# A change to a kernel

A Trainium2 kernel in Tile. Each change is traced through the code before it is run; then its result is given, and at the end why.

## The inputs

From the reference program:

~~~python
D_MODEL = 2048
BATCH = 1
SEQ = 256
DEPTH = 1
POOL_WIDTH = D_MODEL // 2
POOL_WINDOWS = (2, 4, 8, 16)
N_POOL_GROUPS = len(POOL_WINDOWS)
POOL_GROUP = POOL_WIDTH // N_POOL_GROUPS
N_Q_HEADS = 16
N_KV_HEADS = 4
GROUP = N_Q_HEADS // N_KV_HEADS
HEAD_DIM = D_MODEL // N_Q_HEADS
NSA_WIDTH = N_Q_HEADS * HEAD_DIM
KV_WIDTH = N_KV_HEADS * HEAD_DIM
CMP_BLOCK = 32
CMP_STRIDE = 16
CMP_HIDDEN = 2 * HEAD_DIM
SEL_BLOCK = 64
N_SEL = 16
WINDOW = 512
Q_BLOCK = 128
ROPE_THETA = 10000.0
EPS = 1e-6
NEG = -1e30
FORCE = 1e6
N_BRANCHES = 2
IN_SPLITS = (POOL_WIDTH, POOL_WIDTH, NSA_WIDTH, KV_WIDTH, KV_WIDTH, KV_WIDTH, KV_WIDTH,
             KV_WIDTH, KV_WIDTH, NSA_WIDTH, 3 * N_Q_HEADS)
D_IN = sum(IN_SPLITS)
kernel_name = "hybrid_pool_nsa_gated_block"
_drawn_inputs = setup_inputs
def setup_inputs(seed: int = 0) -> dict:
    key = jax.random.key(seed)
    ks = jax.random.split(key, 20)
    f32 = jnp.float32
    nrm = lambda k, shape, fan: jax.random.normal(k, shape, f32) * (fan ** -0.5)
    L = DEPTH
    return {
        "x": jax.random.normal(ks[0], (BATCH, SEQ, D_MODEL), f32),
        "norm_w": 1.0 + 0.05 * jax.random.normal(ks[1], (L, D_MODEL), f32),
        "w_in": nrm(ks[2], (L, D_MODEL, D_IN), D_MODEL),
        "pool_mix": nrm(ks[3], (L, N_POOL_GROUPS, POOL_GROUP, POOL_GROUP), POOL_GROUP),
        "pool_scale": 1.0 + 0.1 * jax.random.normal(ks[4], (L, POOL_WIDTH), f32),
        "cmp_pe_k": 0.1 * jax.random.normal(ks[5], (L, CMP_BLOCK, HEAD_DIM), f32),
        "cmp_w1_k": nrm(ks[6], (L, CMP_BLOCK, HEAD_DIM, CMP_HIDDEN), CMP_BLOCK * HEAD_DIM),
        "cmp_w2_k": nrm(ks[7], (L, CMP_HIDDEN, HEAD_DIM), CMP_HIDDEN),
        "cmp_pe_v": 0.1 * jax.random.normal(ks[8], (L, CMP_BLOCK, HEAD_DIM), f32),
        "cmp_w1_v": nrm(ks[9], (L, CMP_BLOCK, HEAD_DIM, CMP_HIDDEN), CMP_BLOCK * HEAD_DIM),
        "cmp_w2_v": nrm(ks[10], (L, CMP_HIDDEN, HEAD_DIM), CMP_HIDDEN),
        "w_pool_out": nrm(ks[11], (L, POOL_WIDTH, D_MODEL), POOL_WIDTH),
        "w_nsa_out": nrm(ks[12], (L, NSA_WIDTH, D_MODEL), NSA_WIDTH),
        "w_merge": nrm(ks[13], (L, D_MODEL, N_BRANCHES * D_MODEL), D_MODEL),
        "b_merge": 0.01 * jax.random.normal(ks[14], (L, N_BRANCHES * D_MODEL), f32),
        "w_out": nrm(ks[15], (L, D_MODEL, D_MODEL), D_MODEL),
        "final_norm_w": 1.0 + 0.05 * jax.random.normal(ks[16], (D_MODEL,), f32),
    }
def setup_inputs(seed=0):
    import zlib
    import numpy as np
    out = dict(_drawn_inputs(seed))
    spreads = {}
    factors = {'cmp_pe_k': 8.0,
     'cmp_w1_k': 3.357,
     'cmp_w2_k': 3.213,
     'cmp_pe_v': 7.552,
     'b_merge': 47.565}
    for name, (base, spread) in spreads.items():
        noise = np.random.default_rng([zlib.crc32(name.encode()), seed]).standard_normal(out[name].shape)
        drawn = base * np.exp(spread * noise) if base else spread * noise
        out[name] = __import__('jax').numpy.asarray(drawn.astype(out[name].dtype))
    for name, factor in factors.items():
        out[name] = (out[name] * factor).astype(out[name].dtype)
    return out
~~~

## The kernel

This version passes the check below. Parts that the changes do not touch are left out, as marked.

~~~python
import math
from collections import deque
import numpy as np
import concourse.bass as bass
import concourse.bacc as bacc
import concourse.tile as tile
from concourse import mybir
from concourse.bass_utils import run_bass_kernel_spmd
F32 = mybir.dt.float32
F32R = mybir.dt.float32r
AF = mybir.ActivationFunctionType
OP = mybir.AluOpType
AX = mybir.AxisListType
PSUM = bass.MemoryType.PSUM
D = 2048
S = 256
KT = D // 128
PW = 1024
NQ, NKV, GRP, HD = 16, 4, 4, 128
KVW = NKV * HD
CB, CS, CH = 32, 16, 256
NCMP = (S - CB) // CS + 1
WINDOWS = (2, 4, 8, 16)
EPS = 1e-6
NEG = -1e30
SCALE = HD ** -0.5
NBR = 3 * NQ
# ... lines 28 to 38 left out
PCOLS = list(range(U0, U0 + PW)) + list(range(GP0, GP0 + PW)) + list(range(GB0, GB0 + NBR))
PCH = [(0, 420), (420, 840), (840, 1260), (1260, 1680), (1680, 2096)]
CONST = {}
# ... lines 42 to 47 left out
NCONST = _off + (_off % 2)
NB = 1056
def tables():
    half = HD // 2
    inv = (10000.0 ** (-np.arange(half, dtype=np.float64) / half)).astype(np.float32)
    def rot(pos):
        ang = (pos.astype(np.float32)[:, None] * inv[None, :]).astype(np.float64)
        return np.cos(ang).astype(np.float32), np.sin(ang).astype(np.float32)
# ... lines 56 to 69 left out
    rows = np.arange(128)
# ... lines 71 to 90 left out
def chunk_block(w, cols):
    k = w.shape[0]
    b = np.asarray(w)[:, cols].reshape(k // 256, 2, 128, -1)
    return np.ascontiguousarray(b.transpose(0, 2, 1, 3)).reshape(-1)
class Unit:
    def __init__(self, n, mm=None, post=None):
        self.n, self.mm, self.post = n, mm, post
        self.off = 0
def plan():
    seq = [("p", i) for i in range(3)] + [("mix", 0)] + [("p", 3), ("p", 4)]
    seq += [("kc", 0), ("vc", 0), ("ks", 0), ("w1k", 0), ("kw", 0), ("vs", 0), ("w1v", 0), ("vw", 0)]
    for i in range(4):
        seq += [("gn", i), ("q", i)]
    for i in range(4):
        seq += [("m", i), ("po", i)]
    for i in range(4):
        seq += [("m", 4 + i), ("no", i)]
    seq += [("wo", i) for i in range(4)]
    return seq
KVCOL = {"kc": KC0, "vc": VC0, "ks": KS0, "kw": KW0, "vs": VS0, "vw": VW0}
def columns(kind, i):
    if kind == "p":
        return PCOLS[PCH[i][0]:PCH[i][1]]
    if kind in KVCOL:
        return slice(KVCOL[kind], KVCOL[kind] + KVW)
    if kind == "q":
        return slice(Q0 + i * 512, Q0 + i * 512 + 512)
    if kind == "gn":
        return slice(GN0 + i * 512, GN0 + i * 512 + 512)
    return slice(i * 512, i * 512 + 512)
def width(kind, i):
    return PCH[i][1] - PCH[i][0] if kind == "p" else 512
SOURCE = {"m": "w_merge", "po": "w_pool_out", "no": "w_nsa_out", "wo": "w_out"}
def pack_weights(a):
    out = []
    for kind, i in plan():
        if kind == "mix":
            m = a["pool_mix"].reshape(4, 2, 128, 256).transpose(2, 0, 1, 3).reshape(128, 2, 1024)
            out.append(np.ascontiguousarray(m.transpose(1, 0, 2)).reshape(-1))
        elif kind in ("w1k", "w1v"):
            w = a["cmp_w1_k" if kind == "w1k" else "cmp_w1_v"].reshape(2, 8, 2, 128, CH)
            out.append(np.ascontiguousarray(w.transpose(1, 3, 2, 0, 4)).reshape(-1))
        else:
            w = a[SOURCE.get(kind, "w_in")]
            out.append(chunk_block(w.reshape(w.shape[-2], w.shape[-1]), columns(kind, i)))
    return np.concatenate(out)
def body(nc, tc, d, out):
    wts, xT, xn, cst, bic, nwt, bmr, fnw = (d[k] for k in ("wts", "xT", "xn", "cst", "bic", "nwt", "bmr", "fnw"))
    sb = tc.alloc_tile_pool(name="sb", bufs=1)
    cp = tc.alloc_tile_pool(name="cp", bufs=1)
    pp = tc.alloc_tile_pool(name="pp", bufs=1, space=PSUM)
    def blk(dt, name, shape=None):
        t = sb.tile([128, NB], dt, tag="B", bufs=NBLK, name=name)
        return t
    def half(dt, name):
        return sb.tile([128, 512], dt, tag="H", bufs=NHALF, name=name)
    def small(cols, name, bufs=4):
        return sb.tile([128, cols], F32, tag=f"s{cols}", bufs=bufs, name=name)
    def psum(tag, name):
        return pp.tile([128, 512], F32, tag=tag, bufs={"P": 4, "S": 2, "T": 2}[tag], name=name)
    mm, act, dve, pool = nc.tensor.matmul, nc.scalar.activation, nc.vector, nc.gpsimd
    def split(hi, lo, src, scale=None, eng=None):
        if scale is None:
            act(hi, src, AF.Copy)
            (eng or dve).tensor_tensor(lo, src, hi.bitcast(F32), op=OP.subtract)
        else:
            act(hi, src, AF.Copy, scale=scale)
            dve.scalar_tensor_tensor(lo, src, scale, hi.bitcast(F32), op0=OP.mult, op1=OP.subtract)
    def mm3(o, ah, al, bh, bl, start, stop):
        mm(o, ah, bh, start=start, stop=False)
        mm(o, ah, bl, start=False, stop=False)
        mm(o, al, bh, start=False, stop=stop)
    nw = cp.tile([128, KT], F32, name="nw")
    nc.scalar.dma_start(nw, nwt)
    ct = cp.tile([128, NCONST], F32, name="ct")
    def C(name, *s):
        a, b = CONST[name]
        return ct[:, a:b]
    rstd = cp.tile([128, 2], F32, name="rstd")
    cosr = cp.tile([128, 2, 64], F32, name="cosr")
    sinr = cp.tile([128, 2, 2, 64], F32, name="sinr")
    gates = cp.tile([128, NQ, 2, 3], F32, name="gates")
    ss = cp.tile([128, 2, 2], F32, name="ss")
    ss2 = cp.tile([128, 2, 4], F32, name="ss2")
    lanes = {"a": deque(), "b": deque()}
    def later(lane, gen):
        lanes[lane].append(gen)
    def advance(only=None):
        for lane, qd in lanes.items():
            if only is not None and lane != only:
                continue
            if qd:
                try:
                    next(qd[0])
                except StopIteration:
                    qd.popleft()
    def rms(dst, parts, eps_n):
        k = dst.shape[1]
        v = small(2, "rv")[:, :k]
        r = small(2, "rr")[:, :k]
        t = small(2, "rt")[:, :k]
        dve.tensor_reduce(v, parts, axis=AX.X, op=OP.add)
        dve.tensor_scalar(v, v, 1.0 / D, EPS, op0=OP.mult, op1=OP.add)
        act(r, v, AF.Sqrt)
        dve.reciprocal(r, r)
        dve.tensor_tensor(t, r, r, op=OP.mult)
        dve.tensor_tensor(t, t, v, op=OP.mult)
        dve.tensor_scalar(t, t, -0.5, 1.5, op0=OP.mult, op1=OP.add)
        dve.tensor_tensor(dst, r, t, op=OP.mult)
    xh, xl = [], []
    def x_piece(j):
        st = half(F32, f"xs{j}")
        nc.sync.dma_start(st, xT[j])
        if j % 2 == 0:
            xh.append(blk(F32R, f"xh{j}"))
            xl.append(blk(F32R, f"xl{j}"))
        return st
    def x_split(j, st):
        for k in range(2):
            kt = 2 * j + k
            o = (kt % 4) * 256
            split(xh[kt // 4][:, o:o + 256], xl[kt // 4][:, o:o + 256], st[:, k * 256:k * 256 + 256],
                  scale=nw[:, kt:kt + 1])
    def xs(kt, tok):
        o = (kt % 4) * 256 + tok * 128
        return xh[kt // 4][:, o:o + 128], xl[kt // 4][:, o:o + 128]
    def norms():
        for tok in range(2):
            for hf in range(2):
                b = blk(F32, f"xn{tok}{hf}")
                nc.sync.dma_start(b[:, :1024], xn[tok * 128:tok * 128 + 128, hf * 1024:hf * 1024 + 1024])
                act(b[:, :1024], b[:, :1024], AF.Square, accum_out=ss[:, tok, hf:hf + 1])
        rms(rstd, ss, D)
        for tok in range(2):
            r = rstd[:, tok:tok + 1]
            dve.tensor_scalar(cosr[:, tok], C("cos")[:, tok * 64:tok * 64 + 64], r, None, op0=OP.mult)
            dve.tensor_scalar(sinr[:, tok].rearrange("p a b -> p (a b)"),
                              C("sin")[:, tok * 128:tok * 128 + 128], r, None, op0=OP.mult)
# ... lines 229 to 231 left out
    mixw = []
# ... lines 233 to 235 left out
    def evac_p(i, ps):
        c0, c1 = PCH[i]
        for tok in range(2):
# ... lines 239 to 253 left out
        if i == 2:
# ... lines 255 to 258 left out
    def pool_sums():
        b1 = blk(F32, "b1")
        b2 = blk(F32, "b2")
        nc.sync.dma_start(b1[:, :1024], bic[0])
        nc.sync.dma_start(b2[:, :512], bic[1][:, :512])
        r1 = blk(F32R, "r1")
        r2 = blk(F32R, "r2")
        ic = blk(F32, "ic")
        nc.sync.dma_start(ic[:, :1024], bic[2])
        yield
# ... lines 269 to 318 left out
    vstk = cp.tile([96, NKV, 128], F32R, name="vstk")
    def kth(h, a, b):
        return KTt[h][:, a:b], KTt[h][:, 528 + a:528 + b]
    def rope(ps, tok, name):
        a, b = half(F32, name + "a"), half(F32, name + "b")
        v = ps.rearrange("p (h e c) -> p h e c", h=4, e=2)
        bv = b.rearrange("p (h e c) -> p h e c", h=4, e=2)
        cb = cosr[:, tok][:, None, :].to_broadcast([128, 8, 64])
        dve.tensor_tensor(a.rearrange("p (h c) -> p h c", c=64), ps.rearrange("p (h c) -> p h c", c=64), cb, op=OP.mult)
        for e in range(2):
            sbv = sinr[:, tok, e][:, None, :].to_broadcast([128, 4, 64])
            dve.tensor_tensor(bv[:, :, e], v[:, :, 1 - e], sbv, op=OP.mult)
        pool.tensor_tensor(a, a, b, op=OP.add)
        return a
    def evac_ck(kind, ps):
        nat = []
        for tok in range(2):
# ... lines 336 to 338 left out
        later("a", comp_in(kind, nat))
    def comp_in(kind, nat):
        A = [blk(F32, f"{kind}A{i}") for i in range(2)]
        st = [blk(F32R, f"{kind}S{i}") for i in range(4)]
        cst_[kind] = st
        pe = C("pek" if kind == "kc" else "pev")
        for tok in range(2):
# ... lines 346 to 358 left out
        for w in range(2):
# ... lines 360 to 363 left out
            yield
    def mm_w1(kind, j, ps, hl):
        wh, wl = hl
        st = cst_["kc" if kind == "w1k" else "vc"]
        for k in range(2):
            r = 2 * j + k
            for w in range(2):
                s = st[w * 2 + r // 8][:, (r % 8) * 120:(r % 8) * 120 + 120]
                o = k * 512 + w * 256
                mm(ps[:120, :256], s, wh[:, o:o + 256], start=(r == 0 and w == 0), stop=False)
                mm(ps[:120, :256], s, wl[:, o:o + 256], start=False, stop=(r == 15 and w == 1))
    def comp_out(kind, ps):
        sfx = kind[-1]
        t = half(F32, f"c{sfx}o")
# ... lines 378 to 435 left out
    def evac_k(kind, ps):
        b = 0 if kind == "ks" else 1
        rot = [rope(ps[tok], tok, f"{kind}r{tok}") for tok in range(2)]
        later("a", keys(kind, b, rot))
    def keys(kind, b, rot):
        yield
        for tok in range(2):
            pt = psum("T", f"{kind}T{tok}")
            for h in range(4):
                nc.tensor.transpose(pt[:, h * 128:h * 128 + 128], rot[tok][:, h * 128:h * 128 + 128], C("ident"))
            a = 16 + tok * 256 + b * 128
            for h in range(4):
                hi, lo = kth(h, a, a + 128)
                split(hi, lo, pt[:, h * 128:h * 128 + 128])
            yield
    def evac_v(kind, ps):
        b = 0 if kind == "vs" else 1
        for tok in range(2):
            t = Vt[tok, b] = blk(F32R, f"V{tok}{b}")
            split(t[:, :512], t[:, 512:1024], ps[tok], scale=rstd[:, tok:tok + 1])
    qTt, gnT = {}, {}
    def evac_q(i, ps):
        rot = [rope(ps[tok], tok, f"q{i}r{tok}") for tok in range(2)]
        later("a", queries(i, rot))
    def queries(i, rot):
        yield
        qTt[i] = (blk(F32R, f"qh{i}"), blk(F32R, f"ql{i}"))
        for tok in range(2):
            pt = psum("T", f"qT{i}{tok}")
            for h in range(4):
                nc.tensor.transpose(pt[:, h * 128:h * 128 + 128], rot[tok][:, h * 128:h * 128 + 128], C("ident"))
            hi, lo = (x[:, :1024].rearrange("p (h t) -> p h t", h=4)[:, :, tok * 128:tok * 128 + 128] for x in qTt[i])
            split(hi, lo, pt.rearrange("p (h t) -> p h t", h=4))
            yield
        for pr in range(2):
            later("b", attend(i, pr))
    def evac_gn(i, ps):
        nat = []
        for tok in range(2):
            t = half(F32, f"gn{i}{tok}")
            act(t, ps[tok], AF.Silu, scale=rstd[:, tok:tok + 1])
            nat.append(t)
        later("a", gate_t(i, nat))
    def gate_t(i, nat):
        yield
        gnT[i] = blk(F32, f"gnT{i}")
        for tok in range(2):
            pt = psum("T", f"gT{i}{tok}")
            for h in range(4):
                nc.tensor.transpose(pt[:, h * 128:h * 128 + 128], nat[tok][:, h * 128:h * 128 + 128], C("ident"))
            act(gnT[i][:, :1024].rearrange("p (h t) -> p h t", h=4)[:, :, tok * 128:tok * 128 + 128],
                pt.rearrange("p (h t) -> p h t", h=4), AF.Copy)
            yield
    yTt = {}
    def attend(hk, pr):
        nm = f"{hk}{pr}"
# ... lines 492 to 497 left out
        Ss, cfs = {}, {}
        def scores(g):
            hd = pr * 2 + g
            Sg = Ss[g] = blk(F32, f"S{nm}{g}")
            for j, (tok, a, b, o, m) in enumerate(((0, 0, 272, 0, C("m0")), (1, 0, 272, 272, C("m1")),
                                                   (1, 272, 528, 544, C("m0")[:, 16:]))):
                ps = psum("S", f"S{nm}{g}{j}")[:, :b - a]
                qo = hd * 256 + tok * 128
                kh, kl = kth(hk, a, b)
                mm3(ps, qh[:, qo:qo + 128], ql[:, qo:qo + 128], kh, kl, True, True)
                dve.tensor_tensor(Sg[:, o:o + b - a], ps, m, op=OP.add)
        def probs(g):
# ... lines 510 to 523 left out
            cfs[g] = sm
        def part(Sg, i, b):
            if b == 0:
                return Sg[:, i * 272:i * 272 + 16]
# ... lines 528 to 530 left out
        def weigh(g):
            Sg, sm = Ss[g], cfs[g]
            dve.tensor_tensor(sm[:, 0:1], sm[:, 0:1], C("inval"), op=OP.add)
            dve.reciprocal(sm, sm)
            dve.tensor_tensor(sm, sm, gates[:, hk * 4 + pr * 2 + g].rearrange("p i b -> p (i b)"), op=OP.mult)
            for i in range(2):
                dve.tensor_scalar(Cv[:, i, :, g], part(Sg, i, 0)[:, None, :].to_broadcast([128, 3, 16]),
                                  sm[:, i * 3:i * 3 + 1], None, op0=OP.mult)
                for b in range(1, 3):
                    s = part(Sg, i, b)
                    dve.tensor_scalar(s, s, sm[:, i * 3 + b:i * 3 + b + 1], None, op0=OP.mult)
        def turn(g):
            Sg = Ss[g]
            p1 = psum("T", f"p1{nm}{g}")
            for k in range(4):
                nc.tensor.transpose(p1[:, k * 128:k * 128 + 128], Sg[:, 288 + k * 128:416 + k * 128], C("ident"))
            split(v1h[:, :, g], v1l[:, :, g], p1.rearrange("p (k q) -> p k q", k=4))
            p0 = psum("T", f"p0{nm}{g}")
            for k in range(2):
                nc.tensor.transpose(p0[:, k * 128:k * 128 + 128], Sg[:, 16 + k * 128:144 + k * 128], C("ident"))
            split(v0h[:, :, g], v0l[:, :, g], p0[:, :256].rearrange("p (k q) -> p k q", k=2))
        scores(0)
        yield
        probs(0)
        scores(1)
        yield
        weigh(0)
        probs(1)
        yield
        turn(0)
        weigh(1)
        yield
        turn(1)
# ... lines 564 to 571 left out
            dve.scalar_tensor_tensor(Pv[64:96, :, g], pcv[64:96], C("pair")[64:96, g:g + 1],
                                     Pv[64:96, :, g].bitcast(F32), op0=OP.mult, op1=OP.subtract)
        yield
        po = psum("S", f"po{nm}")
# ... lines 576 to 578 left out
        for i in range(2):
# ... lines 580 to 583 left out
            for k in range(n):
                V = Vt[k // 2, k % 2]
# ... lines 586 to 593 left out
        yield
    gm = {}
    merged = {}
    mh, ml = [], []
    def evac_m(i, ps):
        bb = half(F32, f"bb{i}")
        nc.sync.dma_start(bb, bmr[:, i * 512:i * 512 + 512].to_broadcast([128, 512]))
        for tok in range(2):
            t = gm[tok] = half(F32, f"gm{i}{tok}")
            dve.scalar_tensor_tensor(t, ps[tok], rstd[:, tok:tok + 1], bb, op0=OP.mult, op1=OP.add)
            act(t, t, AF.Sigmoid)
    def evac_po(i, ps):
        for tok in range(2):
            if i % 2 == 0:
                merged[tok, i // 2] = blk(F32, f"mg{tok}{i}")
            dve.tensor_tensor(merged[tok, i // 2][:, (i % 2) * 512:(i % 2) * 512 + 512], ps[tok], gm[tok], op=OP.mult)
    def evac_no(i, ps):
        for tok in range(2):
            t = gm[tok]
            m = merged[tok, i // 2][:, (i % 2) * 512:(i % 2) * 512 + 512]
            dve.tensor_tensor(t, ps[tok], t, op=OP.mult)
            pool.tensor_tensor(m, m, t, op=OP.add)
        later("a", merge_t(i))
    def merge_t(i):
        if i < 3:
            yield
        mh.append(blk(F32R, f"mh{i}"))
        ml.append(blk(F32R, f"ml{i}"))
        for tok in range(2):
            m = merged[tok, i // 2]
            pt = psum("T", f"mT{i}{tok}")
            for h in range(4):
                o = (i % 2) * 512 + h * 128
                nc.tensor.transpose(pt[:, h * 128:h * 128 + 128], m[:, o:o + 128], C("ident"))
            hi, lo = (x[i][:, :1024].rearrange("p (h t) -> p h t", h=4)[:, :, tok * 128:tok * 128 + 128] for x in (mh, ml))
            split(hi, lo, pt.rearrange("p (h t) -> p h t", h=4))
            if i < 3:
                yield
    fn = []
    ot = {}
    def evac_wo(i, tok, ps):
        if not fn:
            for k in range(2):
                f = blk(F32, f"fn{k}")
                nc.sync.dma_start(f[:, :1024], fnw[:, k * 1024:k * 1024 + 1024].to_broadcast([128, 1024]))
                fn.append(f)
        xr = half(F32, f"xr{i}{tok}")
        nc.sync.dma_start(xr, xn[tok * 128:tok * 128 + 128, i * 512:i * 512 + 512])
        if i % 2 == 0:
            ot[tok, i // 2] = blk(F32, f"ot{tok}{i}")
        o = ot[tok, i // 2][:, (i % 2) * 512:(i % 2) * 512 + 512]
        dve.tensor_tensor(xr, ps, xr, op=OP.add)
        act(o, xr, AF.Square, accum_out=ss2[:, tok, i:i + 1])
        f = fn[i // 2][:, (i % 2) * 512:(i % 2) * 512 + 512]
        (pool if i < 3 else dve).tensor_tensor(o, xr, f, op=OP.mult)
    def finish(tok):
        r = small(1, f"fr{tok}")
        rms(r, ss2[:, tok:tok + 1], D)
        for k in range(2):
            o = ot[tok, k][:, :1024]
            if k == 0:
                act(o, o, AF.Copy, scale=r)
            else:
                dve.tensor_scalar(o, o, r, None, op0=OP.mult)
            nc.sync.dma_start(out[tok * 128:tok * 128 + 128, k * 1024:k * 1024 + 1024], o)
    def act_of(kind, kt, tok):
        if kind == "po":
            h, l, k = yph[kt // 4], ypl[kt // 4], kt % 4
        elif kind == "no":
            (h, l), k = yTt[kt // 4], kt % 4
        elif kind == "wo":
            h, l, k = mh[kt // 4], ml[kt // 4], kt % 4
        else:
            return xs(kt, tok)
        o = k * 256 + tok * 128
        return h[:, o:o + 128], l[:, o:o + 128]
    units = []
    tail = []
    def add_chunk(kind, i):
        w = width(kind, i)
        nk = 8 if kind == "po" else 16
        last = kind == "wo" and i == 3
        ps = {}
        def mm_tok(j, hl, tok):
            wh, wl = hl
            if tok not in ps:
                ps[tok] = psum("P", f"{kind}{i}{tok}")
            for k in range(2):
                kt = 2 * j + k
                ah, al = act_of(kind, kt, tok)
                mm3(ps[tok][:, :w], ah, al, wh[:, k * w:k * w + w], wl[:, k * w:k * w + w], kt == 0, kt == nk - 1)
        def mk(j):
            def f(hl):
                mm_tok(j, hl, 0)
                if last:
                    tail.append((mm_tok, j, hl))
                else:
                    mm_tok(j, hl, 1)
            return f
        def post():
            p = [ps[t][:, :w] for t in sorted(ps)]
            if kind == "p":
                evac_p(i, p)
            elif kind in ("kc", "vc"):
                evac_ck(kind, p)
            elif kind in ("ks", "kw"):
                evac_k(kind, p)
            elif kind in ("vs", "vw"):
                evac_v(kind, p)
            elif kind == "q":
                evac_q(i, p)
            elif kind == "gn":
                evac_gn(i, p)
            elif kind == "m":
                evac_m(i, p)
            elif kind == "po":
                evac_po(i, p)
            elif kind == "no":
                evac_no(i, p)
            elif last:
                evac_wo(i, 0, p[0])
                finish(0)
                for f, j, hl in tail:
                    f(j, hl, 1)
                evac_wo(i, 1, ps[1])
                finish(1)
            else:
                for tok in range(2):
                    evac_wo(i, tok, p[tok])
        for j in range(nk // 2):
            units.append(Unit(2 * w, mk(j), post if j == nk // 2 - 1 else None))
    for kind, i in plan():
        if kind == "mix":
            for j in range(2):
                units.append(Unit(1024, lambda hl: mixw.append(hl)))
        elif kind in ("w1k", "w1v"):
            box = {}
            def mk1(j, kind=kind, box=box):
                def f(hl):
                    if not box:
                        box["ps"] = psum("P", kind)
                    mm_w1(kind, j, box["ps"], hl)
                return f
            def post1(kind=kind, box=box):
                later("a", comp_out(kind, box["ps"]))
            for j in range(8):
                units.append(Unit(1024, mk1(j), post1 if j == 7 else None))
        else:
            add_chunk(kind, i)
    off = 0
    for u in units:
        u.off = off
        off += 128 * u.n
    N = len(units)
    raw, hl, xst = {}, {}, {}
    def load(s):
        if s >= N:
            return
        u = units[s]
        if s < 8:
            xst[s] = x_piece(s)
        raw[s] = blk(F32, f"w{s}")
        nc.sync.dma_start(raw[s][:, :u.n], wts[u.off:u.off + 128 * u.n].rearrange("(p n) -> p n", p=128))
    def cut(s):
        if s >= N:
            return
        u = units[s]
        if s < 8:
            x_split(s, xst.pop(s))
        h, l = blk(F32R, f"h{s}"), blk(F32R, f"l{s}")
        r = raw.pop(s)
        split(h[:, :u.n], l[:, :u.n], r[:, :u.n])
        hl[s] = (h, l)
    for s in range(AHEAD):
        load(s)
        if s == 2:
            nc.scalar.dma_start(ct, cst)
    for s in range(CUT):
        cut(s)
    for s in range(N):
# ... lines 774 to 777 left out
        if s == 5:
            norms()
# ... lines 780 to 782 left out
    sb_left = [q for q in lanes.values() if q]
    assert not sb_left, "work left over"
    for p in (pp, cp, sb):
        p.release()
NBLK = 46
NHALF = 8
AHEAD = 6
CUT = 2
def build():
    nc = bacc.Bacc("TRN2", target_bir_lowering=False, num_devices=1, dynamic_dma_scratch_size=1024)
    return nc
def kernel(**inputs):
# ... lines 795 to 806 left out
    cst = np.zeros((128, NCONST), np.float32)
# ... lines 808 to 811 left out
    bic = np.zeros((3, 128, 1024), np.float32)
    bic[0] = band[:, :, :256].reshape(128, 1024)
    bic[1, :, :512] = band[:, :, 256:].reshape(128, 512)
    bic[2] = t["icnt"]
# ... lines 816 to 820 left out
    d = {k: nc.dram_tensor(k, v.shape, F32, kind="ExternalInput").ap() for k, v in arrays.items()}
    out = nc.dram_tensor("out", (S, D), F32, kind="ExternalOutput").ap()
# ... lines 823 to 828 left out
~~~

## The check

Each version is built for the chip and then run in the instruction-level simulator with its race detector on. The run must end, and the outputs must be finite and agree with the reference within bounds. A version can fail by a data race, a semaphore race, a deadlock, NaN or inf, wrong values, a read of memory that it has not written, or a refusal by the build. The simulator fills memory that was never written with NaN and refuses most reads of bytes that still belong to an earlier tile. Tile gives a tile its slot at its first write; tiles of one tag take their slots in the order in which the code first writes them, while other ready work may be reordered; a deadlock over slots is found when the kernel is built.

## Change 1, to the kernel above

~~~diff
--- before.py
+++ after.py
@@ -88,24 +88,31 @@
     t["band"] = band.reshape(128, 1536)
     t["icnt"] = np.ascontiguousarray(np.broadcast_to(icnt.reshape(1, 1024), (128, 1024)))
     return t
-def chunk_block(w, cols):
-    k = w.shape[0]
-    b = np.asarray(w)[:, cols].reshape(k // 256, 2, 128, -1)
-    return np.ascontiguousarray(b.transpose(0, 2, 1, 3)).reshape(-1)
 class Unit:
-    def __init__(self, n, mm=None, post=None):
-        self.n, self.mm, self.post = n, mm, post
+    def __init__(self, n, mm=None, pre=None, post=None):
+        self.n, self.mm, self.pre, self.post = n, mm, pre, post
         self.off = 0
+def units_of(kind, i):
+    if kind == "mix":
+        return 2
+    return 4 if kind == "po" else 8
+def chunk(kind, i=0):
+    return [(kind, i, j) for j in range(units_of(kind, i))]
 def plan():
-    seq = [("p", i) for i in range(3)] + [("mix", 0)] + [("p", 3), ("p", 4)]
-    seq += [("kc", 0), ("vc", 0), ("ks", 0), ("w1k", 0), ("kw", 0), ("vs", 0), ("w1v", 0), ("vw", 0)]
+    seq = []
+    for c in (("p", 0), ("p", 1), ("p", 2), ("mix", 0), ("p", 3), ("p", 4), ("kc", 0), ("vc", 0)):
+        seq += chunk(*c)
+    for w, pair in (("w1k", ("ks", "kw")), ("w1v", ("vs", "vw"))):
+        big = chunk(pair[0]) + chunk(pair[1])
+        for j, u in enumerate(chunk(w)):
+            seq += big[2 * j:2 * j + 2] + [u]
     for i in range(4):
-        seq += [("gn", i), ("q", i)]
+        for kind in ("gn", "q", "m", "po"):
+            seq += chunk(kind, i)
+    for c in (("m", 4), ("m", 5), ("no", 0), ("no", 1), ("m", 6), ("no", 2), ("m", 7), ("no", 3)):
+        seq += chunk(*c)
     for i in range(4):
-        seq += [("m", i), ("po", i)]
-    for i in range(4):
-        seq += [("m", 4 + i), ("no", i)]
-    seq += [("wo", i) for i in range(4)]
+        seq += chunk("wo", i)
     return seq
 KVCOL = {"kc": KC0, "vc": VC0, "ks": KS0, "kw": KW0, "vs": VS0, "vw": VW0}
 def columns(kind, i):
@@ -122,18 +129,21 @@
     return PCH[i][1] - PCH[i][0] if kind == "p" else 512
 SOURCE = {"m": "w_merge", "po": "w_pool_out", "no": "w_nsa_out", "wo": "w_out"}
 def pack_weights(a):
-    out = []
-    for kind, i in plan():
+    packed = {}
+    for kind, i, j in plan():
+        if j:
+            continue
         if kind == "mix":
             m = a["pool_mix"].reshape(4, 2, 128, 256).transpose(2, 0, 1, 3).reshape(128, 2, 1024)
-            out.append(np.ascontiguousarray(m.transpose(1, 0, 2)).reshape(-1))
+            w = m.transpose(1, 0, 2)
         elif kind in ("w1k", "w1v"):
-            w = a["cmp_w1_k" if kind == "w1k" else "cmp_w1_v"].reshape(2, 8, 2, 128, CH)
-            out.append(np.ascontiguousarray(w.transpose(1, 3, 2, 0, 4)).reshape(-1))
+            w = a["cmp_w1_k" if kind == "w1k" else "cmp_w1_v"].reshape(2, 8, 2, 128, CH).transpose(1, 3, 2, 0, 4)
         else:
             w = a[SOURCE.get(kind, "w_in")]
-            out.append(chunk_block(w.reshape(w.shape[-2], w.shape[-1]), columns(kind, i)))
-    return np.concatenate(out)
+            w = w.reshape(w.shape[-2], w.shape[-1])[:, columns(kind, i)]
+            w = w.reshape(w.shape[0] // 256, 2, 128, -1).transpose(0, 2, 1, 3)
+        packed[kind, i] = np.ascontiguousarray(w).reshape(w.shape[0], -1)
+    return np.concatenate([packed[kind, i][j] for kind, i, j in plan()])
 def body(nc, tc, d, out):
     wts, xT, xn, cst, bic, nwt, bmr, fnw = (d[k] for k in ("wts", "xT", "xn", "cst", "bic", "nwt", "bmr", "fnw"))
     sb = tc.alloc_tile_pool(name="sb", bufs=1)
@@ -171,56 +181,61 @@
     sinr = cp.tile([128, 2, 2, 64], F32, name="sinr")
     gates = cp.tile([128, NQ, 2, 3], F32, name="gates")
     ss = cp.tile([128, 2, 2], F32, name="ss")
-    ss2 = cp.tile([128, 2, 4], F32, name="ss2")
-    lanes = {"a": deque(), "b": deque()}
+    ss2 = cp.tile([128, 2, 5], F32, name="ss2")
+    lanes = {k: deque() for k in "eacb"}
     def later(lane, gen):
         lanes[lane].append(gen)
-    def advance(only=None):
-        for lane, qd in lanes.items():
-            if only is not None and lane != only:
-                continue
+    def advance():
+        for qd in lanes.values():
             if qd:
                 try:
                     next(qd[0])
                 except StopIteration:
                     qd.popleft()
-    def rms(dst, parts, eps_n):
-        k = dst.shape[1]
-        v = small(2, "rv")[:, :k]
-        r = small(2, "rr")[:, :k]
-        t = small(2, "rt")[:, :k]
-        dve.tensor_reduce(v, parts, axis=AX.X, op=OP.add)
-        dve.tensor_scalar(v, v, 1.0 / D, EPS, op0=OP.mult, op1=OP.add)
+    def rsqrt(r, v):
+        t = small(2, "rt")[:, :v.shape[1]]
         act(r, v, AF.Sqrt)
         dve.reciprocal(r, r)
         dve.tensor_tensor(t, r, r, op=OP.mult)
         dve.tensor_tensor(t, t, v, op=OP.mult)
         dve.tensor_scalar(t, t, -0.5, 1.5, op0=OP.mult, op1=OP.add)
-        dve.tensor_tensor(dst, r, t, op=OP.mult)
+        dve.tensor_tensor(r, r, t, op=OP.mult)
     xh, xl = [], []
     def x_piece(j):
         st = half(F32, f"xs{j}")
-        nc.sync.dma_start(st, xT[j])
+        for o in range(0, 512, 256 if j == 0 else 512):
+            w = 256 if j == 0 else 512
+            nc.sync.dma_start(st[:, o:o + w], xT[j][:, o:o + w])
+            if j == 0:
+                unit_load(0, o // 256)
         if j % 2 == 0:
             xh.append(blk(F32R, f"xh{j}"))
             xl.append(blk(F32R, f"xl{j}"))
         return st
-    def x_split(j, st):
-        for k in range(2):
-            kt = 2 * j + k
-            o = (kt % 4) * 256
-            split(xh[kt // 4][:, o:o + 256], xl[kt // 4][:, o:o + 256], st[:, k * 256:k * 256 + 256],
-                  scale=nw[:, kt:kt + 1])
+    def x_split(j, st, k):
+        kt = 2 * j + k
+        o = (kt % 4) * 256
+        split(xh[kt // 4][:, o:o + 256], xl[kt // 4][:, o:o + 256], st[:, k * 256:k * 256 + 256],
+              scale=nw[:, kt:kt + 1])
     def xs(kt, tok):
         o = (kt % 4) * 256 + tok * 128
         return xh[kt // 4][:, o:o + 128], xl[kt // 4][:, o:o + 128]
+    xnt = []
+    def norm_load(k):
+        b = blk(F32, f"xn{k}")
+        nc.sync.dma_start(b[:, :1024], xn[k // 2 * 128:k // 2 * 128 + 128, k % 2 * 1024:k % 2 * 1024 + 1024])
+        xnt.append(b)
     def norms():
-        for tok in range(2):
-            for hf in range(2):
-                b = blk(F32, f"xn{tok}{hf}")
-                nc.sync.dma_start(b[:, :1024], xn[tok * 128:tok * 128 + 128, hf * 1024:hf * 1024 + 1024])
-                act(b[:, :1024], b[:, :1024], AF.Square, accum_out=ss[:, tok, hf:hf + 1])
-        rms(rstd, ss, D)
+        for k in range(4):
+            b = xnt[k][:, :1024]
+            act(b, b, AF.Square, accum_out=ss[:, k // 2, k % 2:k % 2 + 1])
+            if k < 3:
+                yield
+        xnt.clear()
+        v = small(2, "rv")
+        dve.tensor_reduce(v, ss, axis=AX.X, op=OP.add)
+        dve.tensor_scalar(v, v, 1.0 / D, EPS, op0=OP.mult, op1=OP.add)
+        rsqrt(rstd, v)
         for tok in range(2):
             r = rstd[:, tok:tok + 1]
             dve.tensor_scalar(cosr[:, tok], C("cos")[:, tok * 64:tok * 64 + 64], r, None, op0=OP.mult)
@@ -251,21 +266,23 @@
             if a < b:
                 act(gates[:, :, tok, :], ps[tok][:, a - c0:b - c0].rearrange("p (h b) -> p h b", b=3),
                     AF.Sigmoid, scale=r)
+            if tok == 0:
+                yield
         if i == 2:
             later("a", pool_sums())
         if i == 4:
             later("a", pool_mix())
     plh, pll = [], []
+    bt = []
+    def pool_load():
+        bt.extend(blk(F32, f"bt{k}") for k in range(3))
+        for k, w in enumerate((1024, 512, 1024)):
+            nc.sync.dma_start(bt[k][:, :w], bic[k][:, :w])
     def pool_sums():
-        b1 = blk(F32, "b1")
-        b2 = blk(F32, "b2")
-        nc.sync.dma_start(b1[:, :1024], bic[0])
-        nc.sync.dma_start(b2[:, :512], bic[1][:, :512])
+        b1, b2, ic = bt
+        bt.clear()
         r1 = blk(F32R, "r1")
         r2 = blk(F32R, "r2")
-        ic = blk(F32, "ic")
-        nc.sync.dma_start(ic[:, :1024], bic[2])
-        yield
         act(r1[:, :1024], b1[:, :1024], AF.Copy)
         act(r2[:, :512], b2[:, :512], AF.Copy)
         yield
@@ -336,7 +353,9 @@
             t = half(F32, f"{kind}n{tok}")
             act(t, ps[tok], AF.Copy, scale=rstd[:, tok:tok + 1])
             nat.append(t)
-        later("a", comp_in(kind, nat))
+            if tok == 0:
+                yield
+        later("c", comp_in(kind, nat))
     def comp_in(kind, nat):
         A = [blk(F32, f"{kind}A{i}") for i in range(2)]
         st = [blk(F32R, f"{kind}S{i}") for i in range(4)]
@@ -435,7 +454,11 @@
             yield
     def evac_k(kind, ps):
         b = 0 if kind == "ks" else 1
-        rot = [rope(ps[tok], tok, f"{kind}r{tok}") for tok in range(2)]
+        rot = []
+        for tok in range(2):
+            rot.append(rope(ps[tok], tok, f"{kind}r{tok}"))
+            if tok == 0:
+                yield
         later("a", keys(kind, b, rot))
     def keys(kind, b, rot):
         yield
@@ -453,9 +476,15 @@
         for tok in range(2):
             t = Vt[tok, b] = blk(F32R, f"V{tok}{b}")
             split(t[:, :512], t[:, 512:1024], ps[tok], scale=rstd[:, tok:tok + 1])
+            if tok == 0:
+                yield
     qTt, gnT = {}, {}
     def evac_q(i, ps):
-        rot = [rope(ps[tok], tok, f"q{i}r{tok}") for tok in range(2)]
+        rot = []
+        for tok in range(2):
+            rot.append(rope(ps[tok], tok, f"q{i}r{tok}"))
+            if tok == 0:
+                yield
         later("a", queries(i, rot))
     def queries(i, rot):
         yield
@@ -466,7 +495,8 @@
                 nc.tensor.transpose(pt[:, h * 128:h * 128 + 128], rot[tok][:, h * 128:h * 128 + 128], C("ident"))
             hi, lo = (x[:, :1024].rearrange("p (h t) -> p h t", h=4)[:, :, tok * 128:tok * 128 + 128] for x in qTt[i])
             split(hi, lo, pt.rearrange("p (h t) -> p h t", h=4))
-            yield
+            if tok == 0:
+                yield
         for pr in range(2):
             later("b", attend(i, pr))
     def evac_gn(i, ps):
@@ -475,6 +505,8 @@
             t = half(F32, f"gn{i}{tok}")
             act(t, ps[tok], AF.Silu, scale=rstd[:, tok:tok + 1])
             nat.append(t)
+            if tok == 0:
+                yield
         later("a", gate_t(i, nat))
     def gate_t(i, nat):
         yield
@@ -496,11 +528,14 @@
         v0h, v0l = (P0[:, a:a + 512].rearrange("p (k g q) -> p k g q", k=2, g=2) for a in (0, 512))
         qh, ql = qTt[hk]
         Ss, cfs = {}, {}
-        def scores(g):
+        SC = ((0, 0, 272, 0, C("m0")), (1, 0, 272, 272, C("m1")), (1, 272, 528, 544, C("m0")[:, 16:]))
+        def scores(g, js):
             hd = pr * 2 + g
-            Sg = Ss[g] = blk(F32, f"S{nm}{g}")
-            for j, (tok, a, b, o, m) in enumerate(((0, 0, 272, 0, C("m0")), (1, 0, 272, 272, C("m1")),
-                                                   (1, 272, 528, 544, C("m0")[:, 16:]))):
+            if g not in Ss:
+                Ss[g] = blk(F32, f"S{nm}{g}")
+            Sg = Ss[g]
+            for j in js:
+                tok, a, b, o, m = SC[j]
                 ps = psum("S", f"S{nm}{g}{j}")[:, :b - a]
                 qo = hd * 256 + tok * 128
                 kh, kl = kth(hk, a, b)
@@ -539,28 +574,39 @@
                 for b in range(1, 3):
                     s = part(Sg, i, b)
                     dve.tensor_scalar(s, s, sm[:, i * 3 + b:i * 3 + b + 1], None, op0=OP.mult)
-        def turn(g):
+        def turn1(g):
             Sg = Ss[g]
             p1 = psum("T", f"p1{nm}{g}")
             for k in range(4):
                 nc.tensor.transpose(p1[:, k * 128:k * 128 + 128], Sg[:, 288 + k * 128:416 + k * 128], C("ident"))
             split(v1h[:, :, g], v1l[:, :, g], p1.rearrange("p (k q) -> p k q", k=4))
+        def turn0(g):
+            Sg = Ss[g]
             p0 = psum("T", f"p0{nm}{g}")
             for k in range(2):
                 nc.tensor.transpose(p0[:, k * 128:k * 128 + 128], Sg[:, 16 + k * 128:144 + k * 128], C("ident"))
             split(v0h[:, :, g], v0l[:, :, g], p0[:, :256].rearrange("p (k q) -> p k q", k=2))
-        scores(0)
-        yield
+        scores(0, (0, 1))
+        yield
+        scores(0, (2,))
         probs(0)
-        scores(1)
-        yield
+        yield
+        scores(1, (0, 1))
         weigh(0)
+        yield
+        scores(1, (2,))
         probs(1)
         yield
-        turn(0)
+        turn1(0)
+        yield
+        turn0(0)
         weigh(1)
         yield
-        turn(1)
+        yield
+        turn1(1)
+        yield
+        turn0(1)
+        yield
         pc = psum("T", f"pc{nm}")
         for i in range(2):
             nc.tensor.transpose(pc[:96, i * 128:i * 128 + 128], Cn[:, i * 96:i * 96 + 96], C("ident"))
@@ -591,32 +637,43 @@
         cs = slice(pr * 512, pr * 512 + 512)
         dve.tensor_tensor(t, po, gnT[hk][:, cs], op=OP.mult)
         split(yTt[hk][0][:, cs], yTt[hk][1][:, cs], t, eng=pool)
-        yield
     gm = {}
     merged = {}
     mh, ml = [], []
+    bbt = {}
+    def load_bias(i):
+        bbt[i] = half(F32, f"bb{i}")
+        nc.sync.dma_start(bbt[i], bmr[:, i * 512:i * 512 + 512].to_broadcast([128, 512]))
     def evac_m(i, ps):
-        bb = half(F32, f"bb{i}")
-        nc.sync.dma_start(bb, bmr[:, i * 512:i * 512 + 512].to_broadcast([128, 512]))
-        for tok in range(2):
-            t = gm[tok] = half(F32, f"gm{i}{tok}")
+        bb = bbt.pop(i)
+        gm[i] = blk(F32, f"gm{i}")
+        for tok in range(2):
+            t = gm[i][:, tok * 512:tok * 512 + 512]
             dve.scalar_tensor_tensor(t, ps[tok], rstd[:, tok:tok + 1], bb, op0=OP.mult, op1=OP.add)
             act(t, t, AF.Sigmoid)
+            if tok == 0:
+                yield
     def evac_po(i, ps):
+        g = gm.pop(i)
         for tok in range(2):
             if i % 2 == 0:
                 merged[tok, i // 2] = blk(F32, f"mg{tok}{i}")
-            dve.tensor_tensor(merged[tok, i // 2][:, (i % 2) * 512:(i % 2) * 512 + 512], ps[tok], gm[tok], op=OP.mult)
+            dve.tensor_tensor(merged[tok, i // 2][:, (i % 2) * 512:(i % 2) * 512 + 512], ps[tok],
+                              g[:, tok * 512:tok * 512 + 512], op=OP.mult)
+            if tok == 0:
+                yield
     def evac_no(i, ps):
-        for tok in range(2):
-            t = gm[tok]
+        g = gm.pop(4 + i)
+        for tok in range(2):
+            t = g[:, tok * 512:tok * 512 + 512]
             m = merged[tok, i // 2][:, (i % 2) * 512:(i % 2) * 512 + 512]
             dve.tensor_tensor(t, ps[tok], t, op=OP.mult)
             pool.tensor_tensor(m, m, t, op=OP.add)
+            if tok == 0:
+                yield
         later("a", merge_t(i))
     def merge_t(i):
-        if i < 3:
-            yield
+        yield
         mh.append(blk(F32R, f"mh{i}"))
         ml.append(blk(F32R, f"ml{i}"))
         for tok in range(2):
@@ -627,35 +684,53 @@
                 nc.tensor.transpose(pt[:, h * 128:h * 128 + 128], m[:, o:o + 128], C("ident"))
             hi, lo = (x[i][:, :1024].rearrange("p (h t) -> p h t", h=4)[:, :, tok * 128:tok * 128 + 128] for x in (mh, ml))
             split(hi, lo, pt.rearrange("p (h t) -> p h t", h=4))
-            if i < 3:
+            if tok == 0:
                 yield
     fn = []
     ot = {}
-    def evac_wo(i, tok, ps):
+    xrt = {}
+    vs_ = {}
+    def load_res(i):
         if not fn:
+            act(small(1, "warm"), rstd[:, :1], AF.Sqrt)
             for k in range(2):
                 f = blk(F32, f"fn{k}")
                 nc.sync.dma_start(f[:, :1024], fnw[:, k * 1024:k * 1024 + 1024].to_broadcast([128, 1024]))
                 fn.append(f)
-        xr = half(F32, f"xr{i}{tok}")
-        nc.sync.dma_start(xr, xn[tok * 128:tok * 128 + 128, i * 512:i * 512 + 512])
-        if i % 2 == 0:
+        xrt[i] = blk(F32, f"xr{i}")
+        nc.sync.dma_start(xrt[i][:, :1024].rearrange("p (t c) -> p t c", t=2),
+                          xn.rearrange("(t p) c -> p t c", p=128)[:, :, i * 512:i * 512 + 512])
+    def residual(i, tok, ps, a, b, eng):
+        if (tok, i // 2) not in ot:
             ot[tok, i // 2] = blk(F32, f"ot{tok}{i}")
-        o = ot[tok, i // 2][:, (i % 2) * 512:(i % 2) * 512 + 512]
+        c = slice((i % 2) * 512 + a, (i % 2) * 512 + b)
+        o = ot[tok, i // 2][:, c]
+        xr = xrt[i][:, tok * 512 + a:tok * 512 + b]
+        k = 4 if a else i
         dve.tensor_tensor(xr, ps, xr, op=OP.add)
-        act(o, xr, AF.Square, accum_out=ss2[:, tok, i:i + 1])
-        f = fn[i // 2][:, (i % 2) * 512:(i % 2) * 512 + 512]
-        (pool if i < 3 else dve).tensor_tensor(o, xr, f, op=OP.mult)
-    def finish(tok):
-        r = small(1, f"fr{tok}")
-        rms(r, ss2[:, tok:tok + 1], D)
-        for k in range(2):
-            o = ot[tok, k][:, :1024]
-            if k == 0:
-                act(o, o, AF.Copy, scale=r)
-            else:
-                dve.tensor_scalar(o, o, r, None, op0=OP.mult)
-            nc.sync.dma_start(out[tok * 128:tok * 128 + 128, k * 1024:k * 1024 + 1024], o)
+        act(o, xr, AF.Square, accum_out=ss2[:, tok, k:k + 1])
+        eng.tensor_tensor(o, xr, fn[i // 2][:, c], op=OP.mult)
+    def evac_wo(i, ps):
+        for tok in range(2):
+            residual(i, tok, ps[tok], 0, 512, pool)
+            if tok == 0:
+                yield
+    def begin(tok, n):
+        v = vs_[tok] = small(1, f"fv{tok}")
+        dve.tensor_reduce(v, ss2[:, tok, :n], axis=AX.X, op=OP.add)
+        dve.tensor_scalar(v, v, 1.0 / D, EPS, op0=OP.mult, op1=OP.add)
+    def finish(tok, n):
+        v, r = vs_[tok], small(1, f"fr{tok}")
+        dve.tensor_scalar(v, ss2[:, tok, n:n + 1], 1.0 / D, v, op0=OP.mult, op1=OP.add)
+        rsqrt(r, v)
+        rows = slice(tok * 128, tok * 128 + 128)
+        o = ot[tok, 0][:, :1024]
+        dve.tensor_scalar(o, o, r, None, op0=OP.mult)
+        nc.sync.dma_start(out[rows, :1024], o)
+        o = ot[tok, 1][:, :1024]
+        act(o[:, :512], o[:, :512], AF.Copy, scale=r)
+        dve.tensor_scalar(o[:, 512:], o[:, 512:], r, None, op0=OP.mult)
+        nc.sync.dma_start(out[rows, 1024:], o)
     def act_of(kind, kt, tok):
         if kind == "po":
             h, l, k = yph[kt // 4], ypl[kt // 4], kt % 4
@@ -667,107 +742,119 @@
             return xs(kt, tok)
         o = k * 256 + tok * 128
         return h[:, o:o + 128], l[:, o:o + 128]
-    units = []
-    tail = []
-    def add_chunk(kind, i):
+    def chunk_units(kind, i):
         w = width(kind, i)
         nk = 8 if kind == "po" else 16
         last = kind == "wo" and i == 3
         ps = {}
-        def mm_tok(j, hl, tok):
+        held = []
+        def mm_tok(j, hl, k, tok, a=0, b=w):
             wh, wl = hl
-            if tok not in ps:
-                ps[tok] = psum("P", f"{kind}{i}{tok}")
-            for k in range(2):
-                kt = 2 * j + k
-                ah, al = act_of(kind, kt, tok)
-                mm3(ps[tok][:, :w], ah, al, wh[:, k * w:k * w + w], wl[:, k * w:k * w + w], kt == 0, kt == nk - 1)
+            if (tok, a) not in ps:
+                ps[tok, a] = psum("P", f"{kind}{i}{tok}{a}")
+            kt = 2 * j + k
+            ah, al = act_of(kind, kt, tok)
+            mm3(ps[tok, a][:, :b - a], ah, al, wh[:, k * w + a:k * w + b], wl[:, k * w + a:k * w + b],
+                kt == 0, kt == nk - 1)
         def mk(j):
             def f(hl):
-                mm_tok(j, hl, 0)
+                for k in range(2):
+                    for tok in range(1 if last else 2):
+                        mm_tok(j, hl, k, tok)
                 if last:
-                    tail.append((mm_tok, j, hl))
-                else:
-                    mm_tok(j, hl, 1)
+                    held.append((j, hl))
+            return f
+        evac = {"p": evac_p, "q": evac_q, "gn": evac_gn, "m": evac_m, "po": evac_po, "no": evac_no, "wo": evac_wo}
+        def post():
+            if last:
+                begin(0, 3)
+                residual(3, 0, ps[0, 0], 0, 512, dve)
+                finish(0, 3)
+                for a in (0, 256):
+                    for j, hl in held:
+                        for k in range(2):
+                            mm_tok(j, hl, k, 1, a, a + 256)
+                    residual(3, 1, ps[1, a][:, :256], a, a + 256, dve)
+                    if a == 0:
+                        begin(1, 4)
+                finish(1, 4)
+                return
+            p = [ps[t, 0][:, :w] for t in range(2)]
+            if kind in evac:
+                later("e", evac[kind](i, p))
+            else:
+                later("e", (evac_ck if kind in ("kc", "vc") else evac_k if kind in ("ks", "kw") else evac_v)(kind, p))
+        pre = {"m": load_bias, "wo": load_res}.get(kind)
+        n = units_of(kind, i)
+        return [Unit(2 * w, mk(j), pre if j == 2 else None, post if j == n - 1 else None) for j in range(n)]
+    def w1_units(kind):
+        box = []
+        def mk(j):
+            def f(hl):
+                if not box:
+                    box.append(psum("S", kind))
+                mm_w1(kind, j, box[0], hl)
             return f
         def post():
-            p = [ps[t][:, :w] for t in sorted(ps)]
-            if kind == "p":
-                evac_p(i, p)
-            elif kind in ("kc", "vc"):
-                evac_ck(kind, p)
-            elif kind in ("ks", "kw"):
-                evac_k(kind, p)
-            elif kind in ("vs", "vw"):
-                evac_v(kind, p)
-            elif kind == "q":
-                evac_q(i, p)
-            elif kind == "gn":
-                evac_gn(i, p)
-            elif kind == "m":
-                evac_m(i, p)
-            elif kind == "po":
-                evac_po(i, p)
-            elif kind == "no":
-                evac_no(i, p)
-            elif last:
-                evac_wo(i, 0, p[0])
-                finish(0)
-                for f, j, hl in tail:
-                    f(j, hl, 1)
-                evac_wo(i, 1, ps[1])
-                finish(1)
+            later("c", comp_out(kind, box[0]))
+        return [Unit(1024, mk(j), None, post if j == 7 else None) for j in range(8)]
+    made = {}
+    units = []
+    for kind, i, j in plan():
+        if (kind, i) not in made:
+            if kind == "mix":
+                made[kind, i] = [Unit(1024, mixw.append) for _ in range(2)]
+            elif kind in ("w1k", "w1v"):
+                made[kind, i] = w1_units(kind)
             else:
-                for tok in range(2):
-                    evac_wo(i, tok, p[tok])
-        for j in range(nk // 2):
-            units.append(Unit(2 * w, mk(j), post if j == nk // 2 - 1 else None))
-    for kind, i in plan():
-        if kind == "mix":
-            for j in range(2):
-                units.append(Unit(1024, lambda hl: mixw.append(hl)))
-        elif kind in ("w1k", "w1v"):
-            box = {}
-            def mk1(j, kind=kind, box=box):
-                def f(hl):
-                    if not box:
-                        box["ps"] = psum("P", kind)
-                    mm_w1(kind, j, box["ps"], hl)
-                return f
-            def post1(kind=kind, box=box):
-                later("a", comp_out(kind, box["ps"]))
-            for j in range(8):
-                units.append(Unit(1024, mk1(j), post1 if j == 7 else None))
-        else:
-            add_chunk(kind, i)
+                made[kind, i] = chunk_units(kind, i)
+        units.append(made[kind, i][j])
+        units[-1].i = i
     off = 0
     for u in units:
         u.off = off
         off += 128 * u.n
     N = len(units)
     raw, hl, xst = {}, {}, {}
+    def unit_load(s, k=None):
+        u = units[s]
+        if s not in raw:
+            raw[s] = blk(F32, f"w{s}")
+        c = slice(0, u.n) if k is None else slice(k * u.n // 2, (k + 1) * u.n // 2)
+        nc.sync.dma_start(raw[s][:, c], wts[u.off:u.off + 128 * u.n].rearrange("(p n) -> p n", p=128)[:, c])
     def load(s):
         if s >= N:
             return
-        u = units[s]
         if s < 8:
             xst[s] = x_piece(s)
-        raw[s] = blk(F32, f"w{s}")
-        nc.sync.dma_start(raw[s][:, :u.n], wts[u.off:u.off + 128 * u.n].rearrange("(p n) -> p n", p=128))
+        if s:
+            unit_load(s)
+        if s == 2:
+            nc.scalar.dma_start(ct, cst)
+        if 8 <= s < 12:
+            norm_load(s - 8)
+        if s == 18:
+            pool_load()
+        if units[s].pre:
+            units[s].pre(units[s].i)
     def cut(s):
         if s >= N:
             return
         u = units[s]
-        if s < 8:
-            x_split(s, xst.pop(s))
         h, l = blk(F32R, f"h{s}"), blk(F32R, f"l{s}")
         r = raw.pop(s)
-        split(h[:, :u.n], l[:, :u.n], r[:, :u.n])
+        n = u.n // 2
+        if s < 8:
+            st = xst.pop(s)
+            for k in range(2):
+                x_split(s, st, k)
+                if s == 0:
+                    split(h[:, k * n:k * n + n], l[:, k * n:k * n + n], r[:, k * n:k * n + n])
+        if s:
+            split(h[:, :u.n], l[:, :u.n], r[:, :u.n])
         hl[s] = (h, l)
     for s in range(AHEAD):
         load(s)
-        if s == 2:
-            nc.scalar.dma_start(ct, cst)
     for s in range(CUT):
         cut(s)
     for s in range(N):
@@ -776,18 +863,17 @@
         u = units[s]
         u.mm(hl.pop(s))
         if s == 5:
-            norms()
+            later("e", norms())
         if u.post:
             u.post()
         advance()
-    sb_left = [q for q in lanes.values() if q]
-    assert not sb_left, "work left over"
+    assert not any(lanes.values()), "work left over"
     for p in (pp, cp, sb):
         p.release()
 NBLK = 46
 NHALF = 8
 AHEAD = 6
-CUT = 2
+CUT = 3
 def build():
     nc = bacc.Bacc("TRN2", target_bir_lowering=False, num_devices=1, dynamic_dma_scratch_size=1024)
     return nc
~~~

### Trace

1. Hunks in order.
- `Unit` gains `pre`; `plan()` becomes a list of (kind, i, j). w1k is interleaved with ks/kw and w1v with vs/vw, and m/po move between the q chunks.
- `pack_weights` packs rows by (kind, i)[j].
- `ss2` grows to five columns. Lanes become e, a, c, b, and `rms` becomes `rsqrt`.
- `x_piece(0)` and unit 0 load in halves. `norms`, the pool tables, the bias and the residual rows are loaded early (tags B and H).
- Evacuations become generators on lane e (tag P).
- `attend` is split finer (S, T, B). `gm` moves from H to B.
- `finish` splits into `begin`/`finish`. The last chunk holds its weights and runs token 1 in two 256-column halves.
- w1 accumulates in tag S. CUT goes from 2 to 3.

2. Do packed bytes match offsets? `u.off` advances by 128*u.n in `plan()` order, and the pack concatenates `packed[kind, i][j]` in that same order. Mix has shape[0]=2, each row 128*1024. w1 transposes to (8,128,2,2,256), so a row is 128*1024. po has 1024/256 = 4 rows, equal to `units_of`. p0 has u.n = 840, a row of 128*840. They match.

3. First trips. `load(0)` calls `x_piece(0)`. It writes st[0:256], then `unit_load(0, 0)` writes columns 0:420, then both second halves. `if s:` skips a repeat. `cut(0)` reads halves of n = 420, all written. `units` and `unit_load` exist before the call. `ct` still loads at s == 2, ahead of any use.

4. Norms. Units 8..11 trigger `norm_load(0..3)`, six units ahead, so at s = 2..5. The generator is queued at s = 5 and runs k = 0,1,2,3 at s = 5,6,7,8. `evac_p(0)` is queued at s = 7 behind it in lane e, and runs at 9 and 10. Is rstd written first? Yes: lane e is FIFO and `rsqrt(rstd, v)` is in the last norms trip.

5. P holds 4. p0's two tiles live to s = 10 while p1's two start at 8: four. p2 starts at 16, and p1's evacuation ends at 16. Later chunks evacuate in the finishing unit and the next, again four. wo3 uses (0,0), (1,0), (1,256), and wo2's leftover is freed at wo3's first unit. No excess. The w1 box left P for S. Each w1 accumulation is one S tile over 24 units, and the other slot can cycle. The boxes finish before the first `attend`. Any S use in `pool_mix` and `comp_out` is not printed.

6. Zero regions: do interleaved groups disturb each other's written-bits? ks tokens and the w1 box are separate tiles, each a whole bank of 512 fp32. The Trainium skill's PSUM page says `first_mm` clears only its own bank's bits in the written quadrants. Separate banks close it. In mm_w1 start is only at r == 0, w == 0. In `chunk_units` start is at kt == 0 of each tile, and the halves (1,0) and (1,256) are different tiles.

7. Are w1 operands ready? kc ends at some unit E. Its evacuation ends at E+1 and `comp_in` starts there on lane c, apart from the pool work. w1k0 follows vc (8), ks0, ks1, so it is unit E+11. The printed part of `comp_in` has two yields; its other lines are left out. w1v starts 24 units after w1k, so vc's `comp_in` has room.

8. Attend timing, counting units from gn0. Group i starts at 28i. q ends at 28i+15, rope ends at +16, `queries` runs +16,+17,+18 and queues two attends. The printed yields give 11 trips each, so 22 trips: 18..39, and the next q is ready at 46. Group 3: 102 to about 123. m4, m5 fill 112..127 and no0 starts at 128. yTt[3] is read at no0's j = 6, unit 134. Closed by ten units of slack for unseen yields.

9. gm and merged. `evac_m(i)` and `evac_po(i)` share lane e, so `gm[i]` exists when popped. m4 and m5 are both pending under separate keys. bb is loaded by `pre` at j == 2 and read at the last unit. po0 comes at 24, with `pool_mix` queued far earlier. `merge_t(3)` yields at wo0 j=0, then runs at j=1 and j=2; wo0 reads mh[3] at kt = 12, j = 6.

10. Does B run out of its 46 slots? Take unit 90, in attend(2,1): x 8, K 2, V 4, yp 4, q 2, gnT 1, yT 6, merged 4, scores and P tiles about 5: 36. In code order the pipeline adds four raw and eight h/l at the cut: 48, above 46.

11. Is 48 a deadlock? With no other B slot to come free, a slot waits for ever if its last reader depends on a later B tile that waits for it, or, where the order is fixed, is queued behind that tile's write on the same engine. The matmuls of s, s+1, s+2 read h/l already written and need P space. They may go ahead of `cut(s+3)`. The tiles that must stay are raw s+3..s+6 and the h/l being made, 6, giving 42. Step 10's excess costs time, not a cycle, on the printed lines.

12. End: wo3 holds 8 pairs = 16 blocks, mh/ml 8, ot 4, fn 2, xr 1: 31. H: bb adds one tile while gm's two leave H. kc/vc naturals 4 plus ks rope 4 reach 8 at worst, and each b is freed by its pool add without a new H tile.

13. Final norm. Token 0: `begin(0, 3)` sums columns 0..2 after wo2's evacuation ended at wo3's first unit, and `finish` adds column 3. Token 1: half a = 0 writes column 3, `begin(1, 4)` sums 0..3, half 256 writes column 4 and `finish(1, 4)` adds it. EPS enters once. Is `v` as both output and pointer scalar a hazard? It is one [128,1] read per partition feeding the same instruction. Earlier writes come from separate instructions that Tile orders. All ten ss2 entries that are read are written; token 0's column 4 is never read.

14. Operands. New pool work is `tensor_tensor` on SBUF only (`o`, `xr`, `fn`); the PSUM add stays on dve. The `load_res` DMA keeps partition in dim 0 on both sides. Output halves 0:512 and 512:1024 are both scaled before their DMA. Space grows by 8 bytes in ss2, or one 32-byte pad.

15. Leftover work: the last lane e item, wo2, ends at wo3's first unit; merges and attends ended earlier. The assert holds.

16. Weighing: no printed line gives a certain fault. The riskiest item is B-slot pressure with CUT = 3 and merged live during attention, closed by step 11's independent matmuls. Next is w1k0 after `comp_in`, with 10 units of room. The forecast is a pass, with the remaining doubt on a slot deadlock at build.

Verdict before the run: it passes the check (chance of passing: 80 in 100).

### Result

The version passed the check.

## Why change 1 passed

A near version read memory that it had not written, or went out of bounds:

~~~text
RuntimeError: Attempt to read data for sbuf tensor rstd_69 (id: 8) accessed memory that's uninitialized
~~~

From that version to this one:

~~~diff
--- before.py
+++ after.py
@@ -863,5 +863,5 @@
         u = units[s]
         u.mm(hl.pop(s))
-        if s == 9:
+        if s == 5:
             later("e", norms())
         if u.post:
~~~

The riskiest place is the first use of `rstd`. `rsqrt(rstd, v)` is now in the last trip of a generator, and `evac_p` is a generator on the same lane "e". `advance()` steps only `qd[0]`, so the lane runs in the order of `later` calls.

With `if s == 5:`, `norms()` enters first and takes its four trips at s = 5, 6, 7 and 8. The last trip writes `rstd`. `evac_p(0)` is queued by p0's last unit, s = 7, and waits behind it. It takes its trips at 9 and 10, so the writer precedes the reader in program order and Tile can order the pair.

With `if s == 9:`, `evac_p(0)` is alone at the head at s = 7 and runs at 7 and 8, before any instruction that writes `rstd` has been issued. No wait can help, because no earlier write exists. The message names `rstd_69` as uninitialized. The reader is likely `evac_p`; the line that sets its `r` is left out, and `AF.Sigmoid, scale=r` is the printed trace of it.

The input tiles are also in time: `norm_load` runs for units 8 to 11, six units ahead by `AHEAD`. The deciding rule comes from the code; the message confirms the read of unwritten bytes. A chip run of either version is not run.

The trace in hindsight. The forecast was right. Step 4 decided it: its trips 5 to 8 and 9 to 10 recount correctly.

False words:
- Step 5, "one S tile over 24 units": w1k sits at positions 2 to 23 of its stretch, a span of 22.
- Step 10, "K 2": `KTt[h]` with hi at 0 and lo at 528 is one tile per head, so four. If these are B tiles, as the width 1056 suggests, its 36 becomes 38 and its 48 becomes 50. Step 11's 42 becomes 44, still under 46.
- Step 13, "All ten ss2 entries that are read": nine are read, four for token 0 and five for token 1.

Steps 5, 7, 8, 10 and 11 rest partly on left-out lines or estimates. The pass settles the slot-deadlock doubt and the room for `comp_in`.

To carry over. When direct calls become generators on one first-in, first-out lane, list for each shared tile the unit at which its writer and its first reader are queued, and count trips to confirm that the writer's last trip comes before the reader's first.
